# A change to a kernel

A Trainium2 kernel in Tile. Each change is traced through the code before it is run; then its result is given, and at the end why.

## The inputs

From the reference program:

~~~python
D_MODEL = 1024
BATCH = 1
SEQ = 2048
DEPTH = 1
HEAD_DIM = 64
HEADS_PER_GROUP = 8
DILATION_GROUPS = ((128, 1), (512, 4), (2048, 16))
N_GROUPS = len(DILATION_GROUPS)
ATTN_QKV_WIDTH = N_GROUPS * HEADS_PER_GROUP * HEAD_DIM
ATTN_OUT_WIDTH = HEADS_PER_GROUP * HEAD_DIM
BAND_BLOCK = 128
ROPE_THETA = 10000.0
LRU_WIDTH = 1024
LRU_BLOCKS = 16
LRU_BLOCK_WIDTH = LRU_WIDTH // LRU_BLOCKS
CONV_WIDTH = 4
LRU_C = 8.0
N_BRANCHES = 2
SPLIT_SIZES = (ATTN_QKV_WIDTH, ATTN_QKV_WIDTH, ATTN_QKV_WIDTH, ATTN_OUT_WIDTH,
               LRU_WIDTH, LRU_WIDTH, N_BRANCHES * D_MODEL)
IN_WIDTH = sum(SPLIT_SIZES)
SPLIT_POINTS = [int(v) for v in np.cumsum(SPLIT_SIZES)[:-1]]
DEEPNORM_ALPHA = (2.0 * DEPTH) ** 0.25
DEEPNORM_BETA = (8.0 * DEPTH) ** -0.25
LN_EPS = 1e-5
NEG_INF = -1e30
kernel_name = "hybrid_dilated_attn_rglru_deepnorm"
~~~

The reference program's inputs, by name, type and shape:

~~~text
x: float32 [1, 2048, 1024]
w_in: float32 [1, 1024, 9216]
b_in: float32 [1, 9216]
conv_w: float32 [1, 4, 1024]
conv_b: float32 [1, 1024]
lru_wr: float32 [1, 16, 64, 64]
lru_br: float32 [1, 1024]
lru_wi: float32 [1, 16, 64, 64]
lru_bi: float32 [1, 1024]
lru_lambda: float32 [1, 1024]
w_attn_proj: float32 [1, 512, 1024]
w_lru_proj: float32 [1, 1024, 1024]
w_out: float32 [1, 1024, 1024]
b_out: float32 [1, 1024]
ln_gain: float32 [1, 1024]
ln_bias: float32 [1, 1024]
~~~

## The kernel

This version passes the check below. Parts that the changes do not touch are left out, as marked.

~~~python
from contextlib import ExitStack
import concourse.bass as bass
import concourse.tile as tile
from concourse import mybir
from concourse.masks import make_identity
from concourse._compat import with_exitstack
F32 = mybir.dt.float32
F32R = mybir.dt.float32r
AF = mybir.ActivationFunctionType
ALU = mybir.AluOpType
PSUM = bass.MemoryType.PSUM
DRAM = bass.MemoryType.DRAM
P = 128
S = 2048
D = 1024
KT = 8
NCH = 4
CH = 512
HP = 4
NEG = 1e30
ALPHA = 2.0 ** 0.25
EPS = 1e-5
FT_Q, FT_K, FT_V = 0, 12, 24
FT_GA, FT_U, FT_GL, FT_MA, FT_MB = 36, 40, 48, 56, 64
@with_exitstack
def hybrid_block_kernel(ctx: ExitStack, tc: tile.TileContext, a: dict, out: bass.AP):
    nc = tc.nc
    sp, act, dve, pool, pe = nc.sync, nc.scalar, nc.vector, nc.gpsimd, nc.tensor
    def flat(t):
# ... lines 30 to 41 stand in the diff
    wo_scr = [dram.tile([P, D], F32, name=f"wo_scr{k}") for k in range(8)]
    u_scr = [dram.tile([P, CH], F32, name=f"u_scr{i}") for i in range(8)]
    cst = ctx.enter_context(tc.tile_pool(name="cst", bufs=1))
    ident = cst.tile([P, P], F32, name="ident")
    make_identity(nc, ident)
    mask = cst.tile([P, 256], F32, name="mask")
    pool.memset(mask, 0.0)
    pool.affine_select(out=mask[:, 0:P], in_=mask[:, 0:P], pattern=[[1, P]],
                       compare_op=ALU.is_ge, fill=NEG, base=0, channel_multiplier=-1)
    pool.affine_select(out=mask[:, P:256], in_=mask[:, P:256], pattern=[[-1, P]],
                       compare_op=ALU.is_ge, fill=NEG, base=0, channel_multiplier=1)
    b72 = cst.tile([P, 72], F32, name="b72")
    act.dma_start(b72, a["b_in"])
    bh = cst.tile([P, 72], F32, name="bh")
# ... lines 56 to 60 left out
    X = ctx.enter_context(tc.tile_pool(name="X", bufs=1))
    def big(slot, shape, dt, name):
        return (Y if slot[0] == "Y" else Z if slot[0] == "Z" else X).tile(shape, dt, name=name, tag=slot)
    now = {"n": 0}
    late, pe_late = [], []
    def later(lag, fn):
        late.append((now["n"] + lag, fn))
    def pe_later(lag, fn):
        pe_late.append((now["n"] + lag, fn))
    def run(queue):
        due = [x for x in queue if x[0] <= now["n"]]
        queue[:] = [x for x in queue if x[0] > now["n"]]
        for _, fn in due:
            fn()
    E = mybir.EngineType
    ctx.enter_context(tc.manual_schedule(engines={E.PE, E.Activation, E.DVE, E.Pool, E.SP}))
    UNIT = {1: "A11", 2: "A12", 3: "S4", 4: "A22", 5: "S1", 6: "S2", 7: "S3"}
    BLK = {1: "B11", 2: "B21", 3: "B22", 4: "T4", 5: "T1", 6: "T2", 7: "T3"}
# ... lines 79 to 81 left out
    stA = ctx.enter_context(ExitStack())
    sl_p = stA.enter_context(tc.tile_pool(name="sl_p", bufs=1))
    ps = stA.enter_context(tc.tile_pool(name="ps", bufs=2, space=PSUM))
# ... lines 85 to 88 left out
    def take(name, dt=F32R):
        if not vacant:
            raise RuntimeError(f"no slot at {now['n']}: {[x[1].name if hasattr(x[1],'name') else x[1] for x in home.values()]} chains {len(chains)}")
        i = vacant.pop(0)
        t = sl_p.tile([P, CH], dt, tag=f"s{i}", name=name)
        home[id(t)] = (i, t)
        return t
    def give(*ts):
        for t in ts:
            vacant.append(home.pop(id(t))[0])
    def give_sent(*ts):
        for t in ts:
            later(2, lambda t=t: give(t))
    lo_vacant = list(range(NL))
    def take_lo(name):
        i = lo_vacant.pop(0)
        return i, sl_p.tile([P, 2, CH], F32R, tag=f"lo{i}", name=name)
# ... lines 106 to 112 left out
    class Ask:
        def __init__(self, lag=1, need=0, keep=3, cond=None, **eng):
            self.lag, self.need, self.cond, self.eng = lag, need and need + keep, cond, eng
    def spend(**eng):
        for k, v in eng.items():
# ... lines 118 to 121 left out
    def run_chains():
        for ch in list(chains):
            while True:
                t, ask, gen, rank = ch
                if now["n"] < t + ask.lag or len(vacant) < ask.need:
# ... lines 127 to 137 left out
    XB = {}
    xr = {}
    def new_block(n):
        XB[n] = big(XSLOT[n], [P, 4, 2, CH], F32R, f"x{n}") if XSLOT[n] != "XA" else \
            sl_p.tile([P, 4, 2, CH], F32R, tag="XA", name=f"x{n}")
    def hi_lo(n, kk, src, eng=dve):
        t = XB[n][:, kk]
        act.activation(t[:, 0], src, AF.Copy)
        eng.tensor_tensor(out=t[:, 1], in0=src, in1=flat(t[:, 0]), op=ALU.subtract)
# ... lines 147 to 153 left out
        eng.tensor_tensor(out=out, in0=in0, in1=in1, op=op)
# ... lines 155 to 165 left out
    def sums(s):
        def add(n, x, y):
            t = raw[s, n] = take(f"{n}_{s}", F32)
            tt(pool if plan[s][0] and n == "S4" else dve, t, raw[s, x], raw[s, y], ALU.add)
        if plan[s][0]:
            add("S1", "A21", "A22")
            spend(DVE=.9)
        add("S2", "S1", "A11")
        add("S4", "S2", "A12")
# ... lines 175 to 178 left out
    def sum3(s):
        t = raw[s, "S3"] = raw.pop((s, "A21"))
        tt(dve, t, t, raw[s, "A11"], ALU.add)
        spend(DVE=.9)
    def prep_w(s, j):
        n = units_of(s)[j]
        r = raw.pop((s, n))
        h = take(f"h{n}_{s}")
        act.activation(h, r, AF.Copy)
        spend(ACT=.66)
        if (s, j // 2) not in LO:
            LO[s, j // 2] = take_lo(f"l{j}_{s}")
        l = LO[s, j // 2][1][:, j % 2]
        if plan[s][2] is None or not plan[s][0]:
            eng = pool if j % 2 == 0 and s not in (0, 1, len(seq)) else dve
            tt(eng, l, r, flat(h), ALU.subtract)
            if eng is pool:
# ... lines 196 to 200 left out
        if plan[s][2] and not plan[s][0] and (j % 2 or j == 6):
            jj = j - j % 2
            t = LO[s, j // 2][1][:, 0:j - jj + 1]
            later(2, lambda: sp.dma_start(wl_scr[plan[s][3]][:, jj:j + 1], flat(t)))
    def load_lo(s, j):
        t = LO[s, j // 2] = take_lo(f"l{j}_{s}")
        n = 1 if j == 6 else 2
        sp.dma_start(flat(t[1][:, 0:n]), wl_scr[plan[s][3]][:, j:j + n])
    def units_of(s):
        return ("A11", "A12", "A21", "A22") if plan[s][2] is None else [UNIT[p] for p in plan[s][2]]
# ... lines 211 to 213 left out
    def qk_chain(rw, f, c):
# ... lines 215 to 217 left out
        nm = f"{f}_{c}"
        yield Ask(need=1)
        sw = take("sw" + nm)
        for b in range(4):
            sp.dma_start(flat(sw)[32 * b:32 * b + 32], flat(rw)[32 * (b ^ 1):32 * (b ^ 1) + 32])
        yield Ask(lag=2, DVE=1.2 if c < 2 else 1.0, POOL=1.7)
        cos, sin = CS[c % 2]
        tt(dve, flat(rw), flat(rw), cos, ALU.mult)
        tt(pool, flat(sw), flat(sw), sin, ALU.mult)
        yield Ask(lag=1, need=1 if g else 0, DVE=1.2 if g else 1.0)
        if g == 0:
            rp = rw
            tt(dve, flat(rp), flat(rw), flat(sw), ALU.add)
            give(sw)
        else:
            rp = take("rp" + nm)
            v, r = "p (j r) -> p j r", 4 if g == 1 else 16
            tt(dve, blocks(flat(rp), g), flat(rw).rearrange(v, r=r), flat(sw).rearrange(v, r=r), ALU.add)
            give(rw, sw)
        if not isq:
            yield Ask()
            sp.dma_start(qk_scr["k", u][:, c * CH:(c + 1) * CH], flat(rp))
            give_sent(rp)
            return
        yield Ask(need=1, ACT=.66, DVE=.9)
        hi = take("hi" + nm)
        act.activation(hi, flat(rp), AF.Copy, scale=0.125)
        dve.scalar_tensor_tensor(out=rp, in0=flat(rp), scalar=0.125, in1=flat(hi), op0=ALU.mult, op1=ALU.subtract)
        yield Ask()
        for t, part in ((hi, "qh"), (rp, "ql")):
            dst = qk_scr[part, u]
            if g == 2:
                sp.dma_start(dst.rearrange("p (r i) -> p r i", r=16)[:, :, 32 * c:32 * c + 32],
                             flat(t).rearrange("p (r i) -> p r i", r=16))
# ... lines 252 to 261 stand in the diff
        st = {}
        def turn():
            tp = st["tp"] = ps.tile([P, 4, P], F32, tag="t", name=f"vtp{f}_{c}", bufs=2)
            for b in range(4):
                pe.transpose(tp[:, b, :], flat(vt)[:, b * P:(b + 1) * P], ident)
            give(vt)
        yield Ask(cond=lambda: tog["n"] < 2)
        tog["n"] += 1
# ... lines 270 to 279 stand in the diff
        yield Ask()
        sp.dma_start(dst, t)
        give_sent(t)
    def mg_chain(y, sgn, f, c, bank=None):
        i = f - FT_MA
        if bank is None:
            yield Ask(lag=0, ACT=.66)
        act.activation(y, y if bank is None else bank, AF.Tanh, scale=0.5 * sgn, bias=bh[:, f:f + 1])
        if now["n"] >= base[NQ - 1]:
            act.dma_start(mg_scr[i * P:(i + 1) * P, c * CH:(c + 1) * CH], y)
            give(y)
            return
        if base[len(seq) - 2] + 3 <= now["n"] < base[len(seq) + 2]:
            act.dma_start(mg_scr[i * P:(i + 1) * P, c * CH:(c + 1) * CH], y)
# ... lines 294 to 299 left out
    def silu_chain(y, sgn, f, c):
        yield Ask(lag=0, ACT=1.32, need=1)
        t = take(f"si{f}_{c}", F32)
        act.activation(t, y, AF.Tanh, scale=0.5 * sgn, bias=bh[:, f:f + 1])
        act.activation(y, y, AF.Identity, scale=0.5 * sgn, bias=bh[:, f:f + 1])
        yield Ask(DVE=.75)
        dve.scalar_tensor_tensor(out=y, in0=t, scalar=1.0, in1=y, op0=ALU.add, op1=ALU.mult)
        give(t)
        cs = slice(c * CH, (c + 1) * CH)
        if f < FT_U:
            i = f - FT_GA
            yield Ask()
            sp.dma_start(ga_scr[i * P:(i + 1) * P, cs], y)
            give_sent(y)
        else:
# ... lines 315 to 319 left out
            sp.dma_start(hb_scr[i * P:(i + 1) * P, cs], y)
            give_sent(y)
    lrn = cst.tile([P, 4, 8], F32, name="lrn")
    ubs = sl_p.tile([P, 8, 5, 5], F32, name="ubs")
    hst = sl_p.tile([P, 8, 2], F32, name="hst")
    ub_free = [sl_p.tile([P, CH + 4], F32, name=f"ub{j}") for j in range(3)]
    GLG, GW = {}, {}
    begun, gated, done = ({i: 0 for i in range(8)} for _ in range(3))
    gate = {"busy": False, "live": 0}
    put_off = (0, 2, 4, 6)
    def lru(i, c, ub):
        nm = f"{i}_{c}"
        f = FT_U + i
        if c == 1 and i in put_off:
            yield Ask(lag=0, need=1, keep=1, cond=lambda: len(ub_free) > 1)
            ub = ub_free.pop(0)
            sp.dma_start(ub[:, 3:3 + CH], u_scr[i])
        bring_gw = c in ((0, 1) if i in put_off else (0, 2))
        if bring_gw:
            yield Ask(lag=0, need=1, keep=1)
            gr = take("gr" + nm, F32)
            sp.dma_start(gr[:, 0:P], a["wr"][i])
            sp.dma_start(gr[:, P:2 * P], a["wi"][i])
        if c == 1 and i in put_off:
            yield Ask(lag=4)
        yield Ask(lag=0, need=1, keep=6, cond=lambda: gate["live"] < 2 and begun[i] == c, ACT=1.3, DVE=2.7)
        gate["live"] += 1
        begun[i] += 1
        v = take("v" + nm, F32)
        act.activation(ub[:, 0:3], ubs[:, i, c, 0:3], AF.Copy)
        act.activation(v, ub[:, 0:CH], AF.Identity, scale=lrn[:, 0, i:i + 1], bias=lr[:, 4, i:i + 1])
        for j in range(1, 4):
            dve.scalar_tensor_tensor(out=v, in0=ub[:, j:j + CH], scalar=lrn[:, j, i:i + 1], in1=v,
                                     op0=ALU.mult, op1=ALU.add)
        act.activation(ubs[:, i, c + 1, 0:3], ub[:, CH:CH + 3], AF.Copy)
        ub_free.append(ub)
        if bring_gw:
            yield Ask(ACT=.4, DVE=.4, lag=2, need=1, keep=1)
            w = GW[i] = take("gw" + nm)
            act.activation(w[:, 0:2 * P], gr[:, 0:2 * P], AF.Copy)
            tt(dve, w[:, 2 * P:], gr[:, 0:2 * P], flat(w[:, 0:2 * P]), ALU.subtract)
            give(gr)
        yield Ask(lag=0, cond=lambda: gated[i] == c)
# ... lines 363 to 367 left out
        yield Ask(lag=2, cond=lambda: not gate["busy"])
# ... lines 369 to 382 left out
        yield Ask(lag=2, need=3, keep=1, ACT=3.3, DVE=.75)
# ... lines 384 to 387 left out
        act.activation(e, tr, AF.Exp, scale=sp2n[:, i:i + 1], bias=sp2n[:, i:i + 1])
        act.activation(e, e, AF.Identity, scale=0.5, bias=half_t)
        act.activation(tr, tr, AF.Tanh, scale=sp2[:, i:i + 1], bias=sp2[:, i:i + 1])
# ... lines 391 to 400 left out
        act.activation(tr, tr, AF.Identity, bias=one_t)
# ... lines 402 to 434 left out
        for p, (kind, f0, f1) in enumerate(seq):
            plan.append((h, ((f0, kind), (f1, kind)), None if p == 0 else EDGE if p == len(seq) - 1 else FIRST if p == 1 else MID, p, kind))
    NQ = len(plan)
    ticks = [8 if pl[2] is None else 7 for pl in plan]
    base = [sum(ticks[:s]) for s in range(NQ + 1)]
# ... lines 440 to 445 left out
    def result(s, fi, c, bank, u):
        kind = plan[s][4]
        f = plan[s][1][fi][0]
        sgn = -1.0 if fi else 1.0
        nm = f"{f}_{c}"
# ... lines 451 to 478 left out
    def product(s, j):
        order = plan[s][2]
        if order is None:
            fi, k, c = PLAIN[j]
            n, x, first, last, end = f"A{fi + 1}{k + 1}", XB[f"B{k + 1}{c + 1}"], k == 0, k == 1, c == 1
        else:
            n, x, first, last, end = UNIT[order[j]], XB[BLK[order[j]]], True, True, True
# ... lines 486 to 503 left out
    def evacuate(s, j):
        half, _, order, _, _ = plan[s]
        b = Q["b"]
        c0, c1 = 2 * half, 2 * half + 1
# ... lines 508 to 569 left out
    for s, pl in enumerate(plan):
        if pl[0] and pl[4] == "ug":
# ... lines 572 to 574 left out
            at(base[s] - 12, lambda i=i: start_chain(lru(i, 1, None)))
# ... lines 576 to 582 left out
    def comb(kk):
        r11, r12, r22 = (xr["c" + b, kk] for b in ("B11", "B12", "B22"))
        tt(dve, r11, r11, r12, ALU.subtract)
        tt(dve, r12, r22, r12, ALU.subtract)
        tt(dve, r22, r11, r22, ALU.add)
        spend(DVE=2.1)
    def comb4(kk):
        tt(dve, xr["cB21", kk], xr["cB22", kk], xr["cB21", kk], ALU.subtract)
# ... lines 591 to 601 left out
    def bring(t, b, c):
        at(t - 3, lambda: [keep_raw(b, c, kk) for kk in K4])
        at(t, lambda: [one_block(b, kk) for kk in K4])
    E0 = base[len(seq)] - 7
    for t, b, c in ((2, "B11", 2), (3, "B21", 2), (6, "B12", 3), (7, "B22", 3)):
        bring(E0 + t, b, c)
# ... lines 608 to 613 left out
    for f in range(8):
        at(base[len(seq) + 16 + f], lambda f=f: sp.dma_start(wf_scr[f], a["w_f1"][f]))
        at(base[len(seq) + 24 + f], lambda f=f: sp.dma_start(wo_scr[f], a["w_out"][f * P:(f + 1) * P]))
# ... lines 617 to 626 left out
    at(base[len(seq)] - 10, drop_cs)
    at(base[len(seq)] + 12, lambda: load_cs(1))
    HALF = (slice(0, 64), slice(64, P))
    USLOT = (("X3", "X2"), ("X0", "X4"), ("Y0", "X1"))
    VSLOT = {(0, 0): "X5", (2, 0): "Y1", (1, 0): "Y2", (0, 1): "X5", (2, 1): "Y1", (1, 1): "Y2"}
    units = {}
    def unit(u):
        return (0, 2, 1)[u % 3], u // 3
    def unit_parts(u):
        qs, ks = USLOT[u % 3]
        g, hp = unit(u)
        q = {n: qk_scr[n, 4 * g + hp] for n in ("qh", "ql", "k")}
        units[u] = [None, None]
        def k_part(j):
            cols = slice(j * S // 2, (j + 1) * S // 2)
            def split(t):
                K = units[u][1]
                if u == 0:
                    act.activation(K[:, 0, t], flat(K[:, 1, t]), AF.Copy)
                    eng = dve
                else:
                    pool.tensor_copy(K[:, 0, t], flat(K[:, 1, t]))
                    eng = pool
                eng.tensor_tensor(out=K[:, 1, t], in0=flat(K[:, 1, t]), in1=flat(K[:, 0, t]), op=ALU.subtract)
            def fn():
                if j == 0:
                    units[u][1] = big(ks, [P, 2, S], F32R, f"B{u}")
# ... lines 654 to 660 stand in the diff
                if i == 0:
                    units[u][0] = big(qs, [P, 2, S], F32R, f"A{u}")
                sp.dma_start(flat(units[u][0][:, i]), q[n])
            return fn
        return [k_part(0), k_part(1), q_part(0, "qh"), q_part(1, "ql")]
    VT = {}
    def v_parts(g, j):
        src = v_scr[g][j]
# ... lines 669 to 675 stand in the diff
                elif g == 1:
                    sp.dma_start(V[:, 4 * i:4 * i + 4], src[i * CH:(i + 1) * CH].rearrange("(j r) f -> j r f", r=4))
                else:
                    sp.dma_start(V[:, 4 * i:4 * i + 4], src.rearrange("(i r) f -> i r f", r=16)[:, 4 * i:4 * i + 4])
            return fn
        return [part(i) for i in range(4)]
    def scales():
        lam = lr[:, 7, :]
        yield Ask(lag=1, DVE=.4)
        t = [cst.tile([P, 8], F32, name=f"spt{i}") for i in range(4)]
        dve.tensor_scalar(out=t[0], in0=lam, scalar1=-1.0, scalar2=None, op0=ALU.mult)
        dve.tensor_tensor(out=t[1], in0=lam, in1=t[0], op=ALU.min)
        act.activation(t[1], t[1], AF.Exp)
        yield Ask(lag=1, DVE=.4)
        dve.tensor_scalar(out=t[2], in0=t[1], scalar1=2.0, scalar2=None, op0=ALU.add)
        yield Ask(lag=1, DVE=.8)
        dve.reciprocal(out=t[2], in_=t[2])
        dve.tensor_tensor(out=t[1], in0=t[1], in1=t[2], op=ALU.mult)
        dve.tensor_tensor(out=t[2], in0=t[1], in1=t[1], op=ALU.mult)
        dve.tensor_scalar(out=t[3], in0=t[2], scalar1=1.0 / 17, scalar2=1.0 / 15, op0=ALU.mult, op1=ALU.add)
        for c in (13, 11, 9, 7, 5, 3, 1):
            yield Ask(lag=1, DVE=.4)
            dve.tensor_tensor(out=t[3], in0=t[3], in1=t[2], op=ALU.mult)
            dve.tensor_scalar(out=t[3], in0=t[3], scalar1=1.0 / c, scalar2=None, op0=ALU.add)
        dve.tensor_tensor(out=t[3], in0=t[3], in1=t[1], op=ALU.mult)
        dve.tensor_scalar(out=t[0], in0=t[0], scalar1=0.0, scalar2=2.0, op0=ALU.max, op1=ALU.mult)
        dve.scalar_tensor_tensor(out=sp2, in0=t[3], scalar=4.0, in1=t[0], op0=ALU.mult, op1=ALU.add)
# ... lines 703 to 748 left out
    first, second, third, firstv = unit_parts(0), unit_parts(1), unit_parts(2), v_parts(0, 0)
    low = NS
    where = [(s, j) for s in range(NQ) for j in range(ticks[s])]
    for T, (s, j) in enumerate(where):
# ... lines 753 to 758 left out
        for fn in events.pop(T, []):
# ... lines 760 to 762 left out
        if s == NQ - 1:
            for fn in ((), first[:2], first[2:], second[:2], firstv, second[2:], ())[j]:
# ... lines 765 to 777 left out
        n += 1
        assert n < len(where) + 60, (len(chains), late, pe_late)
    now["n"] = n
    assert not events, events
    stA.close()
    stB = ctx.enter_context(ExitStack())
    at_p = stB.enter_context(tc.tile_pool(name="at_p", bufs=2, reuse_waits="tile"))
    Y = stB.enter_context(tc.tile_pool(name="Y", bufs=1, reuse_waits="tile"))
    aps = stB.enter_context(tc.tile_pool(name="aps", bufs=2, space=PSUM, reuse_waits="tile"))
    def prev(g, n):
        if g == 0:
            return n - 1 if n >= 1 else None
        if g == 1:
# ... lines 791 to 870 stand in the diff
        if scale is None:
            act.activation(h, r, AF.Copy)
            eng.tensor_tensor(out=l, in0=r, in1=flat(h), op=ALU.subtract)
        else:
            act.activation(h, r, AF.Copy, scale=scale)
            dve.scalar_tensor_tensor(out=l, in0=r, scalar=scale, in1=flat(h), op0=ALU.mult, op1=ALU.subtract)
    def prep_wl(f, lag):
        if f % 2 == 0:
            WL["t"] = big(("X2", "X5", "X0", "X1")[f // 2], [P, 2, 2, 8, P], F32R, f"wl{f}")
        t = WL[f] = WL["t"][:, f % 2]
        for j in range(2):
            ks = slice(4 * j, 4 * j + 4)
            sp.dma_start(flat(t[:, 1, ks]), wf_scr[f][:, 4 + 4 * j:8 + 4 * j])
            later(lag, lambda ks=ks: split(t[:, 0, ks], t[:, 1, ks], 0.5))
    def load_h(c, k, lag):
        if k % 4 == 0:
# ... lines 887 to 919 stand in the diff
    for f in range(4, 8):
        prep_wl(f, f - 3)
    stB.close()
    Z = ctx.enter_context(tc.tile_pool(name="Z", bufs=1, reuse_waits="tile"))
# ... lines 924 to 979 stand in the diff
        t = WA[f] = WA["t"][:, f % 4]
        sp.dma_start(flat(t[:, 1]), wf_scr[f][:, 0:4])
        later(lag, lambda: split(t[:, 0], t[:, 1], 0.5))
    def load_wo(k):
        if k % 2 == 0:
            WO["t"] = big(("Z2", "X5", "X0", "X1")[k // 2], [P, 2, 2, D], F32R, f"wo{k}")
        WO[k] = WO["t"][:, k % 2]
        for j in range(2):
            cs = slice(j * CH, (j + 1) * CH)
            sp.dma_start(flat(WO[k][:, 1, cs]), wo_scr[k][:, cs])
    def split_wo(k, j):
        cs = slice(j * CH, (j + 1) * CH)
        split(WO[k][:, 0, cs], WO[k][:, 1, cs])
    def load_at(c, k, lag):
        if k == 0:
            AT[c] = big("X2", [P, 4, 2, CH], F32R, f"at{c}")
# ... lines 996 to 1002 stand in the diff
        c, f = divmod(n, 8)
        GB[n] = gt(f"gB{n}")
        sp.dma_start(GB[n], mg_scr[D + f * P:D + (f + 1) * P, c * CH:(c + 1) * CH])
    def yb_job(n):
        c, f = divmod(n, 8)
        cs = slice(c * CH, (c + 1) * CH)
        run(late)
        if n + 2 < 32:
            load_gb(n + 2)
        yb = fp.tile([P, CH], F32, tag="y", name=f"yb{c}{f}", bufs=4)
        for k in range(8):
            xx = HH[c, k]
            pe.matmul(yb, WL[f][:, 0, k], xx[:, 0], start=(k == 0), stop=False)
# ... lines 1016 to 1019 left out
        gb = GB.pop(n)
        dve.scalar_tensor_tensor(out=gb, in0=gb, scalar=1.0, in1=yb, op0=ALU.add, op1=ALU.mult)
        later(1, lambda: sp.dma_start(yb_scr[f * P:(f + 1) * P, cs], gb))
        now["n"] += 1
    YG = {}
    def load_ya(i):
        c, f = divmod(i, 8)
        cs = slice(c * CH, (c + 1) * CH)
        YG[i] = gt(f"gA{i}"), rc_p.tile([P, CH], F32, tag="rc", name=f"ybr{i}")
        sp.dma_start(YG[i][0], mg_scr[f * P:(f + 1) * P, cs])
        sp.dma_start(YG[i][1], yb_scr[f * P:(f + 1) * P, cs])
    load_gb(0)
    load_gb(1)
    for n in range(32):
        c, f = divmod(n, 8)
        if c + 1 < NCH:
            for k in range(2 * f, 2 * f + 2) if f < 4 else ():
                load_h(c + 1, k, min(k + 2, 7) - f)
        elif f < 4:
            for k in range(2 * f, 2 * f + 2):
                prep_wa(k, k + 2 - f if k < 6 else 4)
        if n in (12, 14, 28, 29, 30, 31):
            load_wo({12: 0, 14: 1, 28: 2, 29: 3, 30: 4, 31: 5}[n])
        if n == 26:
            for k in range(4):
                load_at(0, k, k + 2)
        for k in range(1 if 16 <= n < 20 else 2 if n >= 30 else 0):
            later(0, lambda q=wo.pop(0): split_wo(*q))
        yb_job(n)
        if n >= 30:
# ... lines 1050 to 1055 stand in the diff
    for _ in range(5):
        run(late)
        run(pe_late)
        now["n"] += 1
    run(late)
    stC.close()
    vx_p = ctx.enter_context(tc.tile_pool(name="vx_p", bufs=1, reuse_waits="tile"))
    vec = []
    def load_vec(j):
        vec.append(vx_p.tile([P, D], F32, name=f"vec{j}"))
        sp.dma_start(vec[j], a["vecs"][j:j + 1, :].broadcast_to([P, D]))
    epst = cst.tile([P, 1], F32, name="epst")
    dve.memset(epst, EPS)
    ME, XR, MS = {}, {}, {}
    def ya_job(i):
        c, f = divmod(i, 8)
        if i + 3 < 32:
            load_ya(i + 3)
        ga, yb = YG.pop(i)
        ya = fp.tile([P, CH], F32, tag="y", name=f"ya{c}{f}", bufs=4)
# ... lines 1076 to 1080 left out
        if f == 0:
            ME[c] = big(("Z0", "Z1")[c % 2], [P, 8, CH], F32, f"me{c}")
        dve.scalar_tensor_tensor(out=ga, in0=ga, scalar=1.0, in1=ya, op0=ALU.add, op1=ALU.mult)
        pool.tensor_tensor(out=ME[c][:, f], in0=ga, in1=yb, op=ALU.add)
    def load_xr(tt):
        XR[tt] = vx_p.tile([P, D], F32, tag="x", name=f"x{tt}", bufs=3)
        sp.dma_start(XR[tt], a["x"][tt * P:(tt + 1) * P, :])
    def split_m(tt, ks=slice(0, 8)):
        c, b = divmod(tt, 4)
        m = ME[c][:, ks, b * P:(b + 1) * P]
        if ks.start == 0:
            MS[tt] = tuple(vx_p.tile([P, 8, P], F32R, tag=t, name=f"{t}{tt}", bufs=2) for t in ("mh", "ml"))
        mh, ml = (t[:, ks] for t in MS[tt])
        act.activation(mh, m, AF.Copy)
        dve.tensor_tensor(out=ml, in0=m, in1=flat(mh), op=ALU.subtract)
    def out_job(tt):
        rows = slice(tt * P, (tt + 1) * P)
        x = XR.pop(tt)
        dve.scalar_tensor_tensor(out=x, in0=x, scalar=ALPHA, in1=vec[0], op0=ALU.mult, op1=ALU.add)
        mh, ml = MS.pop(tt)
        last = tt == 15
        parts = [slice(0, CH), slice(CH, CH + 256), slice(CH + 256, D)] if last else [slice(0, CH), slice(CH, D)]
        zz = [fp.tile([P, CH], F32, tag="z", name=f"z{tt}{n}", bufs=3)[:, 0:hs.stop - hs.start] for n, hs in enumerate(parts)]
        for k0, k1 in ((0, 6), (6, 8)) if tt == 0 else ((0, 8),) if tt % 4 else ((0, 7), (7, 8)):
            for z, hs in zip(zz, parts):
                for k in range(k0, k1):
                    w = WO[k]
                    pe.matmul(z, mh[:, k], w[:, 0, hs], start=(k == 0), stop=False)
                    pe.matmul(z, mh[:, k], w[:, 1, hs], start=False, stop=False)
                    pe.matmul(z, ml[:, k], w[:, 0, hs], start=False, stop=(k == 7))
        if tt + 1 < 16:
            load_xr(tt + 1)
            split_m(tt + 1, slice(0, 8 if (tt + 1) % 4 else 7))
        st_ = cst.tile([P, 4, 6], F32, tag="st", name=f"st{tt}", bufs=2)
        n = 0
        for z, hs in zip(zz, parts):
            dve.tensor_tensor(out=x[:, hs], in0=x[:, hs], in1=z, op=ALU.add)
            step = 256 if last else CH
            for q in range(hs.start, hs.stop, step):
                dve.bn_stats(out=st_[:, n, :], in_=x[:, q:q + step])
                n += 1
        mv = cst.tile([P, 4], F32, tag="mv", name=f"mv{tt}", bufs=2)
        dve.bn_aggr(out=mv[:, 0:2], in_=st_[:, 0:n])
        act.activation(mv[:, 2:3], mv[:, 1:2], AF.Sqrt, bias=epst)
        halves = (slice(0, CH), slice(CH, D))
        def centre(hs):
            dve.scalar_tensor_tensor(out=x[:, hs], in0=x[:, hs], scalar=mv[:, 0:1], in1=vec[1][:, hs],
                                     op0=ALU.subtract, op1=ALU.mult)
        centre(halves[0])
        dve.reciprocal(out=mv[:, 2:3], in_=mv[:, 2:3])
        dve.tensor_scalar(out=mv[:, 1:2], in0=mv[:, 1:2], scalar1=EPS, scalar2=-0.5, op0=ALU.add, op1=ALU.mult)
        dve.tensor_tensor(out=mv[:, 3:4], in0=mv[:, 2:3], in1=mv[:, 2:3], op=ALU.mult)
        dve.tensor_scalar(out=mv[:, 3:4], in0=mv[:, 3:4], scalar1=mv[:, 1:2], scalar2=1.5, op0=ALU.mult, op1=ALU.add)
        dve.tensor_tensor(out=mv[:, 2:3], in0=mv[:, 2:3], in1=mv[:, 3:4], op=ALU.mult)
        for hs, eng in zip(halves, (sp, act) if last else (act, act)):
            if hs.start:
                centre(hs)
            dve.scalar_tensor_tensor(out=x[:, hs], in0=x[:, hs], scalar=mv[:, 2:3], in1=vec[2][:, hs],
                                     op0=ALU.mult, op1=ALU.add)
# ... lines 1140 to 1204 left out
def kernel(**inputs):
# ... lines 1206 to 1211 left out
    arrays, aps = {}, {}
    for name, v in lay.items():
        arrays[f"in_{name}_dram"] = v
        aps[name] = nc.dram_tensor(f"in_{name}_dram", v.shape, _mybir.dt.from_np(v.dtype), kind="ExternalInput").ap()
# ... lines 1216 to 1220 left out
~~~

## The check

Each version is built for the chip and then run in the instruction-level simulator with its race detector on. The run must end, and the outputs must be finite and agree with the reference within bounds. A version can fail by a data race, a semaphore race, a deadlock, NaN or inf, wrong values, a read of memory that it has not written, or a refusal by the build. The simulator fills memory that was never written with NaN and refuses most reads of bytes that still belong to an earlier tile. Tile gives a tile its slot at its first write; tiles of one tag take their slots in the order in which the code first writes them, while other ready work may be reordered; a deadlock over slots is found when the kernel is built.

## Change 1, to the kernel above

~~~diff
--- before.py
+++ after.py
@@ -30,12 +30,13 @@
         return t.bitcast(F32)
     dram = ctx.enter_context(tc.tile_pool(name="dram", bufs=1, space=DRAM))
     ga_scr = dram.tile([4 * P, S], F32, name="ga_scr")
-    o_scr = [[dram.tile([S, 132], F32, name=f"o_scr{g}{hp}") for hp in range(HP)] for g in range(3)]
+    o_scr = [[dram.tile([P, S], F32, name=f"o_scr{g}{hp}") for hp in range(HP)] for g in range(3)]
+    st_scr = dram.tile([S, 48], F32, name="st_scr")
     at_scr = dram.tile([4 * P, S], F32, name="at_scr")
     hb_scr = dram.tile([D, S], F32, name="hb_scr")
     mg_scr = dram.tile([2 * D, S], F32, name="mg_scr")
     yb_scr = dram.tile([D, S], F32, name="yb_scr")
-    v_scr = [[dram.tile([S, 260], F32, name=f"v_scr{g}{j}") for j in range(2)] for g in range(3)]
+    v_scr = [[dram.tile([S, 256], F32, name=f"v_scr{g}{j}") for j in range(2)] for g in range(3)]
     qk_scr = {(n, u): dram.tile([P, S], F32, name=f"{n}_scr{u}") for u in range(12) for n in ("qh", "ql", "k")}
     wl_scr = [dram.tile([P, 7, CH], F32, name=f"wl_scr{p}") for p in range(36)]
     wf_scr = [dram.tile([P, 12, P], F32, name=f"wf_scr{f}") for f in range(8)]
@@ -252,10 +253,7 @@
             else:
                 sp.dma_start(dst[:, c * CH:(c + 1) * CH], flat(t))
         give_sent(hi, rp)
-    vs_free = [sl_p.tile([P, 4, 130], F32, name=f"vs{j}") for j in range(2)]
-    for t in vs_free:
-        dve.memset(t[:, :, 0:1], 1.0)
-        dve.memset(t[:, :, 129:130], 1.0)
+    vs_free = [sl_p.tile([P, 4, P], F32, name=f"vs{j}") for j in range(2)]
     tog = {"n": 0}
     def v_chain(vt, sgn, f, c):
         g, hp = divmod(f - FT_V, 4)
@@ -270,10 +268,10 @@
         pe_later(2, turn)
         yield Ask(lag=3, cond=lambda: len(vs_free) > 0, ACT=.66)
         vs = vs_free.pop(0)
-        act.activation(vs[:, :, 1:129], st["tp"], AF.Copy, scale=sgn)
+        act.activation(vs, st["tp"], AF.Copy, scale=sgn)
         tog["n"] -= 1
         yield Ask()
-        dst = v_scr[g][hp // 2][c * CH:(c + 1) * CH, (hp % 2) * 130:(hp % 2) * 130 + 130]
+        dst = v_scr[g][hp // 2][c * CH:(c + 1) * CH, (hp % 2) * P:(hp % 2) * P + P]
         sp.dma_start(dst.rearrange("(b p) f -> p b f", p=P), vs)
         vs_free.append(vs)
     def store_chain(t, dst):
@@ -654,7 +652,7 @@
                 sp.dma_start(flat(units[u][1][:, 1, cols]), q["k"][:, cols])
                 for i in range(2):
                     c0 = (2 * j + i) * CH
-                    later(3 + i, lambda c0=c0: split(slice(c0, c0 + CH)))
+                    later(3 + i if u < 2 else 1, lambda c0=c0: split(slice(c0, c0 + CH)))
             return fn
         def q_part(i, n):
             def fn():
@@ -669,7 +667,7 @@
         def part(i):
             def fn():
                 if i == 0:
-                    VT[g, j] = big(VSLOT[g, j], [P, 16, 260], F32, f"V{g}{j}")
+                    VT[g, j] = big(VSLOT[g, j], [P, 16, 256], F32, f"V{g}{j}")
                 V = VT[g, j]
                 if g == 0:
                     sp.dma_start(V[:, 4 * i:4 * i + 4], src[i * CH:(i + 1) * CH].rearrange("(n p) f -> p n f", p=P))
@@ -791,80 +789,103 @@
             return n - 4 if n >= 4 else None
         return None
     st = {}
-    def step_s(m):
-        u, n = divmod(m, 16)
+    sta, ot = {}, {}
+    def first(i, j):
+        u, q = divmod(i, 4)
+        g, _ = unit(u)
+        return 0 if prev(g, 4 * q + j) is not None else P
+    def scores(i):
+        u, q = divmod(i, 4)
         g, _ = unit(u)
         A, B = units[u]
-        pv = prev(g, n)
-        lo = 0 if pv is not None else P
-        s = [aps.tile([P, CH], F32, tag="s", name=f"s{m}{h}", bufs=4) for h in range(2)]
-        if n % 4 == 0:
-            st["osb"] = at_p.tile([P, 4, 132], F32, tag="osb", name=f"osb{m}", bufs=6)
-        osb = st["osb"]
-        for i, (x, y) in enumerate(((0, 0), (1, 0), (0, 1))):
-            for h, hs in enumerate(HALF):
-                q, K = A[hs, x, n * P:(n + 1) * P], B[hs, y]
-                if g == 2:
-                    k = K.rearrange("p (c r i) -> p r c i", c=4, r=16)[:, max(n - 1, 0):n + 1]
-                elif pv is None:
-                    k = K[:, n * P:(n + 1) * P]
-                elif g == 0:
-                    k = K[:, (n - 1) * P:(n + 1) * P]
-                else:
-                    c, r = divmod(n, 4)
-                    k = K[:, (c - 1) * CH:(c + 1) * CH].rearrange("p (c r j) -> p r c j", c=2, r=4)[:, r]
-                pe.matmul(s[h][:, (0 if g == 2 and n else lo):256], q, k, start=(i == 0), stop=(i == 2))
-        p = at_p.tile([P, 2, 256], F32, tag="p", name=f"p{m}", bufs=5)
+        if q == 0:
+            sta[u] = at_p.tile([P, 16, 4], F32, tag="sta", name=f"sta{u}", bufs=3)
+            ot[u] = at_p.tile([P, S], F32, tag="ot", name=f"ot{u}")
+        for w in range(2):
+            s = st["s", i, w] = [aps.tile([P, 2, 256], F32, tag="s", name=f"s{i}{w}{h}", bufs=4) for h in range(2)]
+            for j in range(2):
+                n = 4 * q + 2 * w + j
+                lo = first(i, 2 * w + j)
+                for x, y in ((0, 0), (1, 0), (0, 1)):
+                    for h, hs in enumerate(HALF):
+                        K = B[hs, y]
+                        if g == 2:
+                            k = K.rearrange("p (c r j) -> p r c j", c=4, r=16)[:, n]
+                        elif lo:
+                            k = K[:, n * P:(n + 1) * P]
+                        elif g == 0:
+                            k = K[:, (n - 1) * P:(n + 1) * P]
+                        else:
+                            c, r = divmod(n, 4)
+                            k = K[:, (c - 1) * CH:(c + 1) * CH].rearrange("p (c r j) -> p r c j", c=2, r=4)[:, r]
+                        pe.matmul(s[h][:, j, lo:256], A[hs, x, n * P:(n + 1) * P], k, start=(x + y == 0), stop=(y == 1))
+    def peak(i, j, h):
+        u, q = divmod(i, 4)
+        lo = first(i, j)
+        if h == 0:
+            st["p", i, j] = at_p.tile([P, 2, 256], F32, tag="p", name=f"p{i}{j}", bufs=8)
+        dve.tensor_tensor_reduce(out=st["p", i, j][:, h, lo:256], in0=st["s", i, j // 2][h][:, j % 2, lo:256],
+                                 in1=mask[:, lo:256], scale=1.0, scalar=3e38, op0=ALU.add, op1=ALU.min,
+                                 accum_out=sta[u][:, 4 * q + j, h:h + 1])
+    def expo(i, j, h):
+        u, q = divmod(i, 4)
+        p = st["p", i, j][:, h, first(i, j):256]
+        s = sta[u][:, 4 * q + j]
+        act.activation(p, p, AF.Exp, scale=-1.0, bias=s[:, h:h + 1], accum_out=s[:, 2 + h:3 + h])
+    def turn(i, j):
+        p = st.pop(("p", i, j))
+        pt = st["t", i, j] = aps.tile([P, 4, P], F32, tag="t", name=f"pt{i}{j}", bufs=3)
         for h in range(2):
-            mm = osb[:, n % 4, 130 + h:131 + h]
-            dve.tensor_tensor_reduce(out=p[:, h, lo:256], in0=s[h][:, lo:256], in1=mask[:, lo:256],
-                                     scale=1.0, scalar=3e38, op0=ALU.add, op1=ALU.min, accum_out=mm)
-            act.activation(p[:, h, lo:256], p[:, h, lo:256], AF.Exp, scale=-1.0, bias=mm)
-        st["p", m] = (p, lo, osb)
-    def step_t(m):
-        p, lo, osb = st["p", m]
-        pt = aps.tile([P, 4, P], F32, tag="t", name=f"pt{m}", bufs=2)
-        ptb = at_p.tile([P, 4, P], F32, tag="pt", name=f"ptb{m}", bufs=3)
-        for h in range(2):
-            for x in range(lo // P, 2):
+            for x in range(first(i, j) // P, 2):
                 pe.transpose(pt[:, 2 * h + x, :], p[:, h, x * P:(x + 1) * P], ident)
-        dst, src = ptb, pt
-        if lo:
-            dst, src = (t.rearrange("p (h x) f -> p h x f", x=2)[:, :, 1, :] for t in (ptb, pt))
-        if m % 3 == 1 or m % 3 and not 176 <= m < 187:
+    def bring(i, j, eng):
+        dst, src = at_p.tile([P, 4, P], F32, tag="pt", name=f"ptb{i}{j}", bufs=5), st["t", i, j]
+        st["t", i, j] = dst
+        if first(i, j):
+            dst, src = (t.rearrange("p (h x) f -> p h x f", x=2)[:, :, 1, :] for t in (dst, src))
+        if eng is act:
             act.activation(dst, src, AF.Copy)
         else:
             dve.tensor_copy(dst, src)
-        st["t", m] = ptb
-    def step_v(m):
-        u, n = divmod(m, 16)
+    def values(i):
+        u, q = divmod(i, 4)
         g, hp = unit(u)
         V = VT[g, hp // 2]
-        vo = 130 * (hp % 2)
-        p, lo, osb = st.pop(("p", m))
-        ptb = st.pop(("t", m))
-        if n % 2 == 0:
-            st["o"] = aps.tile([P, 2, 130], F32, tag="o", name=f"o{m}", bufs=2)
-        o = st["o"]
-        pv = prev(g, n)
-        for h in range(2):
-            for x in range(lo // P, 2):
-                kb = n if x else pv
-                pe.matmul(o[:, n % 2, h * 65:h * 65 + 65], ptb[:, 2 * h + x, :], V[:, kb, vo + h * 65:vo + h * 65 + 65],
-                          start=(x == lo // P), stop=(x == 1))
-        if n % 2:
-            b = n % 4 - 1
-            dve.tensor_copy(osb[:, b:b + 2, 0:130], o)
-        if n % 4 == 3:
-            dst = o_scr[g][hp]
+        o = st["o", i] = aps.tile([P, 4, P], F32, tag="o", name=f"o{i}", bufs=1)
+        for j in range(4):
+            ptb = st.pop(("t", i, j))
+            n = 4 * q + j
+            for x in range(first(i, j) // P, 2):
+                for h, hs in enumerate(HALF):
+                    v0 = P * (hp % 2) + 64 * h
+                    pe.matmul(o[hs, j, :], V[:, n if x else prev(g, n), v0:v0 + 64], ptb[:, 2 * h + x, :],
+                              start=(x == first(i, j) // P), stop=(x == 1))
+    def leave(i):
+        u, q = divmod(i, 4)
+        g, hp = unit(u)
+        o, t = st.pop(("o", i)), ot[u]
+        cs = slice(q * CH, (q + 1) * CH)
+        if g == 0:
+            dve.tensor_copy(t[:, cs].rearrange("p (b q) -> p b q", b=4), o)
+        elif g == 1:
+            dve.tensor_copy(t[:, cs].rearrange("p (j r) -> p j r", r=4), o.rearrange("p r j -> p j r"))
+        else:
+            dve.tensor_copy(t.rearrange("p (j r) -> p j r", r=16)[:, :, 4 * q:4 * q + 4], o.rearrange("p r j -> p j r"))
+        if g < 2:
+            later(1, lambda: sp.dma_start(o_scr[g][hp][:, cs], t[:, cs]))
+        elif q == 3:
+            later(1, lambda: sp.dma_start(o_scr[g][hp], t))
+        if q == 3:
+            f0 = 4 * (3 * hp + g)
+            dst = st_scr[:, f0:f0 + 4]
             if g == 0:
-                dst = dst[(n - 3) * P:(n + 1) * P].rearrange("(b q) f -> q b f", b=4)
-            elif g == 1:
-                c = n // 4
-                dst = dst[c * CH:(c + 1) * CH].rearrange("(q r) f -> q r f", r=4)
+                later(1, lambda: sp.dma_start(dst.rearrange("(n q) f -> q n f", q=P), sta[u]))
+            elif g == 2:
+                later(1, lambda: sp.dma_start(dst.rearrange("(q n) f -> q n f", q=P), sta[u]))
             else:
-                dst = dst.rearrange("(q r) f -> q r f", r=16)[:, n - 3:n + 1]
-            later(2, lambda: act.dma_start(dst, osb))
+                for c in range(4):
+                    later(1, lambda c=c: sp.dma_start(dst[c * CH:(c + 1) * CH].rearrange("(q r) f -> q r f", r=4),
+                                                      sta[u][:, 4 * c:4 * c + 4]))
     WL, WA, WO, HH, AT = {}, {}, {}, {}, {}
     def split(h, l, scale=None, eng=dve):
         r = flat(l)
@@ -887,33 +908,73 @@
             HH["t"] = big((("X3", "X4"), ("Z0", "Z1"))[c % 2][k // 4], [P, 4, 2, CH], F32R, f"h{c}{k}")
         t = HH[c, k] = HH["t"][:, k % 4]
         sp.dma_start(flat(t[:, 1]), hb_scr[k * P:(k + 1) * P, c * CH:(c + 1) * CH])
-        later(lag, lambda: split(t[:, 0], t[:, 1], eng=dve if c else pool))
-    NB = 12 * 16
+        def parts():
+            if c:
+                split(t[:, 0], t[:, 1])
+            else:
+                pool.tensor_copy(t[:, 0], flat(t[:, 1]))
+                pool.tensor_tensor(out=t[:, 1], in0=flat(t[:, 1]), in1=flat(t[:, 0]), op=ALU.subtract)
+        later(lag, parts)
+    NG = 48
     for fn in v_parts(2, 0) + third:
         fn()
-    VORD = {0: (1, 0), 4: (0, 1), 5: (2, 1), 6: (1, 1)}
+    VORD = {1: (1, 0), 16: (0, 1), 20: (2, 1), 24: (1, 1)}
     loads = []
-    for m in range(NB + 4):
-        u, n = divmod(m, 16)
+    for i in range(NG + 2):
+        u = i // 4
+        on, off = i < NG, 0 < i <= NG
         run(late)
-        if m < NB:
-            step_s(m)
-        if 3 <= m < NB + 3:
-            step_t(m - 3)
-        if m >= 4:
-            step_v(m - 4)
-        if n == 1 and 1 <= u <= 9:
+        if i in VORD:
+            loads += v_parts(*VORD[i])
+        if i % 4 == 0 and 1 <= u <= 9:
             loads += unit_parts(u + 2)
-        if n == 7 and u in VORD:
-            loads += v_parts(*VORD[u])
-        if loads:
-            loads.pop(0)()
-        if u == 11 and n in (1, 2):
-            prep_wl(n - 1, 4)
-        if u == 11 and 3 <= n < 11:
-            load_h(0, n - 3, 4)
-        if u == 11 and n in (11, 12):
-            prep_wl(n - 9, 9)
+        for _ in range(2):
+            if loads:
+                loads.pop(0)()
+        if on:
+            scores(i)
+        if i > 1:
+            leave(i - 2)
+        if off:
+            expo(i - 1, 3, 0)
+            expo(i - 1, 3, 1)
+        if on:
+            peak(i, 0, 0)
+            peak(i, 0, 1)
+            expo(i, 0, 0)
+            peak(i, 1, 0)
+        if off:
+            turn(i - 1, 0)
+            bring(i - 1, 0, act)
+            turn(i - 1, 1)
+            bring(i - 1, 1, dve)
+        if on:
+            expo(i, 0, 1)
+            peak(i, 1, 1)
+            peak(i, 2, 0)
+        if off:
+            turn(i - 1, 2)
+            bring(i - 1, 2, act)
+        if on:
+            expo(i, 1, 0)
+        if off:
+            turn(i - 1, 3)
+            bring(i - 1, 3, act if i % 2 and u % 3 != 1 else dve)
+            values(i - 1)
+        if on:
+            peak(i, 2, 1)
+            peak(i, 3, 0)
+            peak(i, 3, 1)
+            expo(i, 1, 1)
+            expo(i, 2, 0)
+            expo(i, 2, 1)
+        if i in (41, 42):
+            prep_wl(i - 41, 4)
+        if 44 <= i < 48:
+            load_h(0, 2 * (i - 44), 1)
+            load_h(0, 2 * (i - 44) + 1, 1)
+        if i in (46, 47):
+            prep_wl(i - 44, 4)
         now["n"] += 1
     now["n"] += 9
     run(late)
@@ -924,56 +985,67 @@
     rc_p = ctx.enter_context(tc.tile_pool(name="rc_p", bufs=4, reuse_waits="tile"))
     fp = ctx.enter_context(tc.tile_pool(name="fp", bufs=2, space=PSUM, reuse_waits="tile"))
     stC = ctx.enter_context(ExitStack())
-    cb_p = stC.enter_context(tc.tile_pool(name="cb_p", bufs=3, reuse_waits="tile"))
+    cb_p = stC.enter_context(tc.tile_pool(name="cb_p", bufs=2, reuse_waits="tile"))
+    wt_p = stC.enter_context(tc.tile_pool(name="wt_p", bufs=1, reuse_waits="tile"))
     def gt(name):
         return rc_p.tile([P, CH], F32, tag="gt", name=name)
+    W = {}
+    def load_stats():
+        W["s"] = wt_p.tile([P, 16, 48], F32, name="stats")
+        sp.dma_start(W["s"], st_scr.rearrange("(b p) f -> p b f", p=P))
+        sel = W["sel"] = wt_p.tile([P, 12, 2, 64], F32R, name="sel")
+        pool.memset(flat(sel), 1.0)
+        for sgn in (1, -1):
+            pool.affine_select(out=sel, in_=flat(sel), pattern=[[-4 * sgn, 12], [-2 * sgn, 2], [0, 64]],
+                               compare_op=ALU.is_ge, fill=0.0, base=0 if sgn > 0 else 1, channel_multiplier=sgn)
+    def weigh():
+        v = W["s"].rearrange("p b (k g f) -> p (b k) g f", g=3, f=4)
+        w = wt_p.tile([P, 64, 3, 2], F32, name="wgt")
+        M = wt_p.tile([P, 64, 2], F32, name="wmx")
+        hl = W["hl"] = wt_p.tile([P, 928], F32R, name="whl")
+        m = [v[:, :, g, 0:2] for g in range(3)]
+        dve.memset(flat(hl[:, 768:]), 0.0)
+        dve.tensor_tensor(out=M, in0=m[0], in1=m[1], op=ALU.min)
+        dve.tensor_tensor(out=M, in0=M, in1=m[2], op=ALU.min)
+        for g in range(3):
+            dve.tensor_tensor(out=w[:, :, g], in0=M, in1=m[g], op=ALU.subtract)
+        act.activation(w, w, AF.Exp)
+        def norm():
+            for g in range(3):
+                dve.tensor_tensor(out=v[:, :, g, 0:2], in0=w[:, :, g], in1=v[:, :, g, 2:4], op=ALU.mult)
+            dve.tensor_tensor(out=M, in0=m[0], in1=m[1], op=ALU.add)
+            dve.tensor_tensor(out=M, in0=M, in1=m[2], op=ALU.add)
+            dve.reciprocal(out=M, in_=M)
+            for g in range(3):
+                dve.tensor_tensor(out=w[:, :, g], in0=w[:, :, g], in1=M, op=ALU.mult)
+            p = hl[:, 0:768].rearrange("p (k g h e) -> p k g h e", g=3, h=2, e=2)
+            act.activation(p[..., 0], w, AF.Copy)
+            dve.tensor_tensor(out=p[..., 1], in0=w, in1=flat(p[..., 0]), op=ALU.subtract)
+        later(1, norm)
+    def spread(c):
+        tp = fp.tile([P, 4, P], F32, tag="ct", name=f"wtp{c}", bufs=1)
+        for b in range(4):
+            k = 48 * (4 * c + b)
+            pe.transpose(tp[:, b, :], flat(W["hl"][:, k:k + P]), ident)
+        wt = W[c] = wt_p.tile([P, CH], F32R, tag="wT", name=f"wT{c}", bufs=2)
+        act.activation(wt.rearrange("p (b q) -> p b q", b=4), tp, AF.Copy)
     def combine(c, hp):
         cs = slice(c * CH, (c + 1) * CH)
         nm = f"{c}{hp}"
-        oc = cb_p.tile([P, 3, 4, 132], F32, tag="oc", name="oc" + nm)
+        oc = cb_p.tile([P, 4, CH], F32, tag="oc", name="oc" + nm)
         for g in range(3):
-            sp.dma_start(oc[:, g], o_scr[g][hp][cs].rearrange("(j r) f -> j r f", r=4))
-        mm = oc[:, :, :, 130:132]
-        ov = [oc[:, g, :, 1:129] for g in range(3)]
-        M = cb_p.tile([P, 4, 2], F32, tag="cM", name="cM" + nm)
-        E_ = cb_p.tile([P, 3, 4, 2], F32, tag="cE", name="cE" + nm)
-        L = cb_p.tile([P, 3, 4, 2], F32, tag="cL", name="cL" + nm)
-        cg = {}
-        def weights():
-            dve.tensor_tensor(out=M, in0=mm[:, 0], in1=mm[:, 1], op=ALU.min)
-            dve.tensor_tensor(out=M, in0=M, in1=mm[:, 2], op=ALU.min)
+            sp.dma_start(oc[:, g], o_scr[g][hp][:, cs])
+        sp.dma_start(oc[:, 3], ga_scr[hp * P:(hp + 1) * P, cs])
+        def mix():
             for g in range(3):
-                dve.tensor_tensor(out=E_[:, g], in0=M, in1=mm[:, g], op=ALU.subtract)
-            act.activation(E_, E_, AF.Exp)
-        def norm():
-            ga = cb_p.tile([P, CH], F32, tag="ga", name="ga" + nm)
-            sp.dma_start(ga, ga_scr[hp * P:(hp + 1) * P, cs])
-            cg["ga"] = ga
-            for g in range(3):
-                dve.tensor_tensor(out=L[:, g, :, 0:1], in0=E_[:, g, :, 0:1], in1=oc[:, g, :, 0:1], op=ALU.mult)
-                dve.tensor_tensor(out=L[:, g, :, 1:2], in0=E_[:, g, :, 1:2], in1=oc[:, g, :, 129:130], op=ALU.mult)
-            dve.tensor_tensor(out=M, in0=L[:, 0], in1=L[:, 1], op=ALU.add)
-            dve.tensor_tensor(out=M, in0=M, in1=L[:, 2], op=ALU.add)
-            dve.reciprocal(out=M, in_=M)
-            for g in range(3):
-                dve.tensor_tensor(out=E_[:, g], in0=E_[:, g], in1=M, op=ALU.mult)
-                o = ov[g].rearrange("p r (e d) -> p r e d", e=2)
-                pool.tensor_tensor(out=o, in0=o, in1=E_[:, g].unsqueeze(3).broadcast_to([P, 4, 2, 64]), op=ALU.mult)
-            pool.tensor_tensor(out=ov[0], in0=ov[0], in1=ov[1], op=ALU.add)
-            pool.tensor_tensor(out=ov[0], in0=ov[0], in1=ov[2], op=ALU.add)
-        def turn():
-            tp = fp.tile([P, 4, P], F32, tag="ct", name="ctp" + nm, bufs=1)
-            for r in range(4):
-                pe.transpose(tp[:, r, :], oc[:, 0, r, 1:129], ident)
-            def gate():
-                ga = cg["ga"]
-                gv = ga.rearrange("p (j r) -> p r j", r=4)
-                dve.tensor_tensor(out=gv, in0=gv, in1=tp, op=ALU.mult)
-                later(1, lambda: sp.dma_start(at_scr[hp * P:(hp + 1) * P, cs], ga))
-            gate()
-        later(1, weights)
-        later(2, norm)
-        pe_later(4, turn)
+                bc = fp.tile([P, CH], F32, tag="z", name=f"bc{nm}{g}", bufs=3)
+                pe.matmul(bc, W["sel"][:, 3 * hp + g].rearrange("p h d -> p (h d)"), W[c], start=True, stop=True)
+                dve.tensor_tensor(out=oc[:, g], in0=oc[:, g], in1=bc, op=ALU.mult)
+            for g in (1, 2):
+                pool.tensor_tensor(out=oc[:, 0], in0=oc[:, 0], in1=oc[:, g], op=ALU.add)
+            pool.tensor_tensor(out=oc[:, 3], in0=oc[:, 0], in1=oc[:, 3], op=ALU.mult)
+            later(1, lambda: sp.dma_start(at_scr[hp * P:(hp + 1) * P, cs], oc[:, 3]))
+        pe_later(1, mix)
     def prep_wa(f, lag):
         if f % 4 == 0:
             WA["t"] = big(("X3", "X4")[f // 4], [P, 4, 2, 4, P], F32R, f"wa{f}")
@@ -996,7 +1068,7 @@
         t = AT[c]
         sp.dma_start(flat(t[:, k, 1]), at_scr[k * P:(k + 1) * P, c * CH:(c + 1) * CH])
         later(lag, lambda: split(t[:, k, 0], t[:, k, 1]))
-    cmb = {3 + (3 * i) // 2: divmod(i, 4) for i in range(16)}
+    cmb = {4 + (3 * i) // 2: divmod(i, 4) for i in range(16)}
     wo = [(k, j) for k in range(4) for j in range(2)] + [(4, 0), (5, 0), (4, 1), (5, 1), (6, 0), (7, 0), (6, 1), (7, 1)]
     GB = {}
     def load_gb(n):
@@ -1050,6 +1122,12 @@
             load_ya(n - 30)
         if n in cmb:
             combine(*cmb[n])
+            if cmb[n][1] == 0:
+                pe_later(0, lambda c=cmb[n][0]: spread(c))
+        if n == 0:
+            load_stats()
+        if n == 1:
+            weigh()
     load_wo(6)
     load_wo(7)
     load_ya(2)
~~~

### Trace

1. Hunks in order.
- DRAM: `o_scr` becomes [P, S], `st_scr` [S, 48] is new, `v_scr` rows shrink to 256.
- `vs` loses its ones columns and their memsets; `v_chain` writes all of `vs`.
- `k_part` splits run at lag 1 for u >= 2; V tiles become [P, 16, 256].
- Attention is regrouped into 48 steps of four blocks, with tags `s`, `t`, `o` (PSUM) and `sta`, `ot`, `p`, `pt` (SBUF); row sums come from `accum_out`.
- `load_h` splits chunk 0 on Pool; `VORD` and the prefetch points move.
- `combine` works on transposed outputs, with weights from `load_stats`, `weigh`, `spread` and a selector matmul; `cb_p` has 2 buffers, `wt_p` is new, `cmb` starts at 4.

2. PSUM space. In `aps`, `s` 4 x [2,256] fp32, `t` 3 x [4,128] and `o` 1 x [4,128] are each 2 KiB: 8 banks. In `fp`, `y` 4, `ct` 1 and `z` 3 make 8. Both fit exactly.

3. Accumulation flags in `scores`. Bank s[h] takes three matmuls for j=0 (start at (0,0), stop at y=1), then three for j=1. The j=1 start clears bits only after j=0 has ended, so its data stays. Do the 64-row halves share a bank? No: h=0 and h=1 have separate tiles, as the row-tile collision rule in the Trainium skill's PSUM page requires.

4. Flags in `values`. `o[hs, j, :]` interleaves h=0 and h=1 across x. The clearing is per bank and quadrant, per the same page; partitions 0-63 and 64-127 are different quadrants, so neither start clears the other. When `first` gives P, only x=1 runs, with start and stop both true, and `turn` and `bring` fill just slots 1 and 3. Operands are V[128 keys, 64] and ptb[128 keys, 128 queries], output [64, 128]: consistent.

5. Ring order at step i. `leave(i-2)` reads the single `o` before `values(i-1)` rewrites it. p(i,j) takes the slot of p(i-2,j), turned at step i-1. ptb(i-1,1) needs the slot freed by `values(i-2)`, already earlier on PE. `expo(i-1,3,*)` precedes `turn(i-1,3)`. At i=0 `off` is false; at i=48 only the old group finishes; at i=49 `leave(47)` runs and its stores go out in `run(late)` after `now["n"] += 9`. `sta[u]` is stored at 4u+6 and its slot reused at 4u+12; `ot[u]` is last read at 4u+6 and reused at 4u+10.

6. V prefetch. At i=16, `VORD` brings V(0,1) into X5, while `values(15)`, the last reader of V(0,0), comes later in the same step. Does it lock? The DMA on SP waits for the old tile's release. `values(15)` needs `scores(16)` (unit 4, loaded at i=8 and 9), the turns, ACT and DVE work and ptb slots; none needs an SP instruction queued behind the V load. So SP stalls and then proceeds, with no cycle. At i=20 V(2,1) waits for `values(19)`, and `scores(20)` uses unit 5 from i=12; at i=24 V(1,1) waits for `values(23)`, and unit 6 was loaded at 18-19 and split by step 19-20. Values are right because `VT` keys differ by j. New unit tiles at 4u follow the last scores of unit u-1 at 4u-1.

7. Tail prefetch. `prep_wl(0)` takes X2 at i=41, after unit 9 ended at 39. X5 at 46 follows `values(39)`. X4 is first written at 46, after unit 10's scores end at 43. X0 and X1 wait until after the loop.

8. Names. `first` is rebound from a list to a function, `bring` and `turn` likewise. The list's uses in the projection loop and the old `bring` calls come before the new definitions; `product` and `v_chain` hold locals. Late lambdas capture per-call locals or default `c=c`.

9. Attention layouts. Group 0: position 128n+q matches `"(n q) f -> q n f"`. Group 1: n=4c+r, position 512c+4q+r matches the four stores. Group 2: n is the residue, position 16q+n matches. `leave` applies the same maps to `ot`. Output features are 64h+d, matching `v0 = P*(hp%2)+64*h` and the rows of `ga_scr`. For g==2, `[:, n]` yields 4 x 32 keys against 128 output columns. All 48 columns of `st_scr` are written by the 12 units.

10. Row sums. `expo` sums exactly the `lo:256` columns that `values` consumes, replacing the ones columns. Masked entries become exp(-1e30+m)=0. Bias column h and sum column 2+h are distinct, and each sum follows its peak.

11. Weights. `v` merges (b k) with stride 12: 4 x 12 = 48. `norm` overwrites m with w*l only after w was taken; M becomes the sum, and w/M is the factor for the unnormalised output. `hl` column 48b+4(3hp+g)+2h+e becomes a partition in `spread`. The selector keeps p >= 4k+2h and p <= 4k+2h+1: exactly the hi and lo rows. The last transpose reads columns 720-847; 768-927 are zeroed, so unused rows are finite and multiplied by zero. Stationary and moving operands are both F32R, the hi and lo parts having been rounded on writing.

12. Schedule of `combine`. Stats load after job 0, `weigh` after job 1, `norm` at tick 3, `spread(0)` due at 5 and the first mix at 6. The lines of `yb_job` that drain `pe_late` are left out; the printed lags put spread before mix. oc(0) is stored at the start of job 7, and oc(2) is taken at its end; oc(1) at 8, oc(3) at 8's end. The two buffers suffice. DVE reads one PSUM operand, and Pool touches only SBUF.

13. SBUF. Attention scratch is 3x256 + 2x8192 + 8x2048 + 5x2048 = 43776 bytes, beside 96 KiB of X and 48 KiB of Y. Later, cb_p 16384 + wt_p 19072 = 35456 bytes, under the 40 KiB of `vx_p` that occupies the same place in the unchanged phase. Space closes.

14. Forecast: no step reached a fault. The riskiest access is the early V load into X5, Y1 and Y2 before the old tile's last matmul; it closes because the slot comes only at release and `values(i-1)` depends on nothing behind that DMA. What remains is the builder's treatment of such an order and of the wide `affine_select`. The change should pass.

Verdict before the run: it passes the check (chance of passing: 77 in 100).

### Result

The version passed the check. It also gave the right result on a Trainium2 chip.

## Why change 1 passed

A near version deadlocked:

~~~text
DeadlockException: Deadlock detected!
Tile oc02_19142 (needed by I-19143, InstDMACopy from kernel.py::1037) is waiting for a slot of tag 'oc' of pool 'cb_p' (bufs=2); all of that tag's slots are held by oc00_19063, oc01_19099.
Tile bc030_19353 (needed by I-19354, InstMatmult from kernel.py::1042) is waiting for a slot of tag 'z' of pool 'fp' (bufs=3); all of that tag's slots are held by bc020_19263, bc021_19266, bc022_19269.
If the tiles on a line above must be live at the same time, raise bufs= for their tag or give some of them another tag.
  line 1295, in kernel: with _tile.TileContext(nc) as tc:
~~~

From that version to this one:

~~~diff
--- before.py
+++ after.py
@@ -811,5 +811,5 @@
                         K = B[hs, y]
                         if g == 2:
-                            k = K.rearrange("p (i r) -> p r i", r=16)[:, n]
+                            k = K.rearrange("p (c r j) -> p r c j", c=4, r=16)[:, n]
                         elif lo:
                             k = K[:, n * P:(n + 1) * P]
@@ -1046,5 +1046,5 @@
             pool.tensor_tensor(out=oc[:, 3], in0=oc[:, 0], in1=oc[:, 3], op=ALU.mult)
             later(1, lambda: sp.dma_start(at_scr[hp * P:(hp + 1) * P, cs], oc[:, 3]))
-        pe_later(2, mix)
+        pe_later(1, mix)
     def prep_wa(f, lag):
         if f % 4 == 0:
@@ -1069,5 +1069,5 @@
         sp.dma_start(flat(t[:, k, 1]), at_scr[k * P:(k + 1) * P, c * CH:(c + 1) * CH])
         later(lag, lambda: split(t[:, k, 0], t[:, k, 1]))
-    cmb = {4 + (4 * i) // 3: divmod(i, 4) for i in range(16)}
+    cmb = {4 + (3 * i) // 2: divmod(i, 4) for i in range(16)}
     wo = [(k, j) for k in range(4) for j in range(2)] + [(4, 0), (5, 0), (4, 1), (5, 1), (6, 0), (7, 0), (6, 1), (7, 1)]
     GB = {}
@@ -1124,5 +1124,5 @@
             combine(*cmb[n])
             if cmb[n][1] == 0:
-                pe_later(1, lambda c=cmb[n][0]: spread(c))
+                pe_later(0, lambda c=cmb[n][0]: spread(c))
         if n == 0:
             load_stats()
~~~

The place that could most easily break is the two-slot `oc` ring of `cb_p`. `manual_schedule` covers SP, so SP keeps code order. An `oc` slot comes free only after `mix` and the `at_scr` store have read it. If a third load precedes that store on SP, it waits for something queued behind it.

With ticks counted from the start of this loop, `yb_job(n)` leaves `now["n"]` at n+1 before `combine` runs. With `4 + (3 * i) // 2`, the first four combines fall after jobs 4, 5, 7 and 8. `pe_later(1, mix)` makes oc00's mix due at 6 and its store at 7, issued by `run(late)` at the start of job 7. `oc02` is asked for at the end of job 7. oc01's store comes at the start of job 8, and `oc03` at its end.

The near version used `4 + (4 * i) // 3`: jobs 4, 5, 6. With `pe_later(2, mix)`, oc00's mix was due at 7 and its store at 8, while `oc02` was loaded after job 6. The message names this: `oc02` waits while oc00 and oc01 hold both slots. `bc030` follows: bc020 to bc022 need `oc02` for their multiply. By these counts either old line alone would still put the load before the store (not run). The rule comes from the message and the code.

The trace in hindsight. Step 12 decided it: "oc(0) is stored at the start of job 7, and oc(2) is taken at its end", and the same for oc(1) and oc(3) at job 8. Recounted, both hold. Step 8's "`bring` and `turn` likewise" is loose: `bring` was already a function, and the earlier `turn`s were locals of `v_chain` and of the old `combine`; its conclusion holds. Step 12 rested on left-out lines of `yb_job` for where `pe_late` is drained; the pass bears its placing out. Step 14 ranked the early V loads as riskiest, whereas the near run shows the tighter margin is the `oc` ring, a single job. The result settles step 14's doubts about the builder's view of the V order and about the wide `affine_select`; the right result on the chip is a separate run from the simulator's.

To carry over. When a change sets a tile ring's buffer count, the spacing of its loads and the lag of its last reader, list by job when each slot's final store is issued and when the next load of that slot is, on the same in-order queue: the store must come first.
